# A change to a kernel

A Trainium2 kernel in raw Bass. Each change is traced through the code before it is run; then its result is given, and at the end why.

## The inputs

From the reference program:

~~~python
D_MODEL = 1024
BATCH = 1
SEQ = 1024
DEPTH = 1
HEAD_DIM = 64
POOL_WINDOWS = (2, 4, 8, 16)
POOL_GROUP_DIM = D_MODEL // 16
POOL_DIM = len(POOL_WINDOWS) * POOL_GROUP_DIM
ATTN_GROUPS = ((128, 1), (512, 4), (2048, 16))
N_ATTN_HEADS = (D_MODEL - POOL_DIM) // HEAD_DIM
HEADS_PER_GROUP = N_ATTN_HEADS // len(ATTN_GROUPS)
ATTN_DIM = N_ATTN_HEADS * HEAD_DIM
D_MIX = POOL_DIM + ATTN_DIM
D_IN = POOL_DIM + 3 * ATTN_DIM
D_FF = 64 * int(math.ceil(8 * D_MODEL / (3 * 64)))
RMS_EPS = 1e-6
kernel_name = "hymba_pool_dilated_alibi_macaron"
_drawn_inputs = setup_inputs
def setup_inputs(seed: int = 0) -> dict:
    key = jax.random.key(seed)
    ks = jax.random.split(key, 20)
    f32 = jnp.float32
    def nrm(k, shape, fan_in):
        return jax.random.normal(k, shape, f32) * (fan_in ** -0.5)
    def gain(k, n):
        return 1.0 + 0.02 * jax.random.normal(k, (DEPTH, n), f32)
    return {
        "x": jax.random.normal(ks[0], (BATCH, SEQ, D_MODEL), f32),
        "g_ffn1_pre": gain(ks[1], D_MODEL),
        "w1_gate": nrm(ks[2], (DEPTH, D_MODEL, D_FF), D_MODEL),
        "w1_up": nrm(ks[3], (DEPTH, D_MODEL, D_FF), D_MODEL),
        "w1_down": nrm(ks[4], (DEPTH, D_FF, D_MODEL), D_FF),
        "g_ffn1_post": gain(ks[5], D_MODEL),
        "g_mix_pre": gain(ks[6], D_MODEL),
        "w_in": nrm(ks[7], (DEPTH, D_MODEL, D_IN), D_MODEL),
        "w_pool_lin": nrm(ks[8], (DEPTH, len(POOL_WINDOWS), POOL_GROUP_DIM, POOL_GROUP_DIM), POOL_GROUP_DIM),
        "pool_scale": gain(ks[9], POOL_DIM),
        "w_out": nrm(ks[10], (DEPTH, D_MIX, D_MODEL), D_MIX),
        "g_mix_post": gain(ks[11], D_MODEL),
        "g_ffn2_pre": gain(ks[12], D_MODEL),
        "w2_gate": nrm(ks[13], (DEPTH, D_MODEL, D_FF), D_MODEL),
        "w2_up": nrm(ks[14], (DEPTH, D_MODEL, D_FF), D_MODEL),
        "w2_down": nrm(ks[15], (DEPTH, D_FF, D_MODEL), D_FF),
        "g_ffn2_post": gain(ks[16], D_MODEL),
    }
def setup_inputs(seed=0):
    import zlib
    import numpy as np
    out = dict(_drawn_inputs(seed))
    spreads = {}
    factors = {'g_ffn1_pre': 3.802,
     'g_ffn1_post': 5.631,
     'g_mix_pre': 3.698,
     'pool_scale': 12.003,
     'g_mix_post': 11.96,
     'g_ffn2_pre': 20.5,
     'g_ffn2_post': 36.563}
    for name, (base, spread) in spreads.items():
        noise = np.random.default_rng([zlib.crc32(name.encode()), seed]).standard_normal(out[name].shape)
        drawn = base * np.exp(spread * noise) if base else spread * noise
        out[name] = __import__('jax').numpy.asarray(drawn.astype(out[name].dtype))
    for name, factor in factors.items():
        out[name] = (out[name] * factor).astype(out[name].dtype)
    return out
~~~

## The kernel

This version passes the check below. Parts that the changes do not touch are left out, as marked.

~~~python
from contextlib import ExitStack
import numpy as np
import concourse.bass as bass
from concourse import mybir
F32 = mybir.dt.float32
F32R = mybir.dt.float32r
ALU = mybir.AluOpType
ACT = mybir.ActivationFunctionType
AX = mybir.AxisListType
P = 128
SEQ, D = 1024, 1024
HALF = SEQ // 2
HT = HALF // P
NT = SEQ // P
DT = D // P
FF = 64 * -(-8 * D // (3 * 64))
HEAD = 64
NGROUP, HPG = 3, 4
# ... lines 19 to 21 left out
N_HEADS = NGROUP * HPG
SIDE = 64
# ... lines 24 to 31 left out
GP, PAIRS, PROD, HALF_D = 10, 11, 7, DT // 2
UNITS = 2 * GP
TAIL0 = 2 * P * GP
TAIL = FF - TAIL0 - P
X_T, Y_T, Z_T = range(3)
# ... lines 37 to 39 left out
M_STEPS = len(M_ORDER)
G_STEPS, D_STEPS = M_STEPS + 6, PAIRS * PROD
M_FRONT = 4
M_AT = {nk: m + 3 if m < M_FRONT else m + 6 for m, nk in enumerate(M_ORDER)}
TAIL_AT = {(X_T, 0): 0, (Y_T, 0): 1, (Z_T, 0): 2, (Z_T, 1): 7, (X_T, 1): 8, (Y_T, 1): 9}
TAIL_BANK = {(X_T, 0): 7, (Y_T, 0): 6, (Z_T, 0): 7, (Z_T, 1): 1, (X_T, 1): 5, (Y_T, 1): 1}
# ... lines 46 to 52 left out
T_LIST = [(0, 0), (0, 1), (1, 0), (0, 2), (1, 2), (0, 3), (1, 1), (1, 3)]\
    + [(n, t) for n in range(2, UNITS) for t in (0, 2, 1, 3)]
T_NO = {nt: i + 1 for i, nt in enumerate(T_LIST)}
POST_LIST = [(0, 1), (0, 2), (0, 3), (1, 1), (1, 2), (1, 3), (0, 4), (1, 4), (0, 5), (1, 5)]\
    + [(n, e) for n in range(2, UNITS) for e in range(1, 6)]
POST_NO = {ne: i + 1 for i, ne in enumerate(POST_LIST)}
POSTS = len(POST_LIST)
TURN2_AFTER = {0: 0, 1: 1, 3: 2, 4: 3}
TURN1_BANK, TURN2_BANK = (6, 0, 2, 4), (2, 0, 2, 6)
S_LIST = [(o, i) for o in (OP_S3, OP_S1, OP_S2, OP_S4) for i in range(HT)]
S_NO = {x: i + 1 for i, x in enumerate(S_LIST)}
N_S = len(S_LIST)
B11, B12, B21, B22 = range(4)
# ... lines 66 to 71 stand in the diff
U_SUMS = [(0, "+", 1), (2, "+", 1), (2, "-", 0), (0, "+", 3), (3, "-", 1)]
H_OF = (7, 8, 1, 0, 4, 5, 6)
C11, C12, C21, C22 = range(4)
ACT_EVAC = [((C11, -1.0), (C12, 1.0)), ((C21, -1.0),), (), ((C22, 1.0),), (), (), ()]
DVE_EVAC = [(), (), ((C11, "+"), (C21, "+")), ((C12, "+"),), ((C11, "+"),), ((C21, "+"), (C22, "-")), ((C22, "+"),)]
W_GROUPS = [(0, 1), (1, 2), (2, 5), (5, 8), (8, 11)]
SQ1_AT, Z_AT, NEW_AT, SQ2_AT, NORM_AT = (0, 1, 2, 3), (2, 4, 6, 9), (3, 5, 7, 10), (4, 6, 8, 11), (6, 8, 10, 13)
TURN_AT, TURN_BANK, LO_AT, EVAC_AT = (14, 15, 17, 18), (4, 6, 4, 6), (15, 16, 18, 19), (11, 12, 12, 13)
RING, ST = 6, 6
LAST_PARTS = [(slice(0, D),)] * (HT - 1) + [(slice(0, HALF), slice(HALF, D))]
RAW_SLOTS = 4
IN_UNITS = (POOL_DIM + 3 * N_HEADS * HEAD) // P
OUT_UNITS = DT
OUT_TILES = [(0, 1), (2, 3, 4), (5, 6, 7)]
_sizes = [G_STEPS, D_STEPS, IN_UNITS, IN_UNITS, 3 * OUT_UNITS, G_STEPS, D_STEPS]
_starts = [sum(_sizes[:n]) for n in range(len(_sizes) + 1)]
G0, D0 = [_starts[0], _starts[5]], [_starts[1], _starts[6]]
# ... lines 89 to 91 left out
LATE0 = D_STEPS - LATE
# ... lines 93 to 128 left out
TR_NAT, TR_ROWS, TR_END = (14, 25), 26, 40
# ... lines 130 to 151 left out
def layer_program(nc, io, out, xs1, xs2):
    hd = nc.dram_tensor("hd_dram", (PROD, PAIRS, P, HALF), F32).ap()
    ctx = ExitStack()
    with ctx:
# ... lines 156 to 162 left out
        def sem(name):
            return ctx.enter_context(nc.semaphore(name))
# ... lines 165 to 202 left out
        st_op = over(32, "st_op", [P, ST, D])
# ... lines 204 to 231 left out
        ps = ctx.enter_context(nc.psum_tensor("ps", [P, 8, 512], F32))
# ... lines 233 to 235 left out
        st_in = [sem(f"st_in{n}") for n in range(ST)]
        wd_in = [[sem(f"wd{b}_in{g}") for g in range(len(W_GROUPS))] for b in range(4)]
# ... lines 238 to 242 left out
        lo_done = sem("lo_done")
        used = sem("used")
        t_done = sem("t_done")
        m1_done = sem("m1_done")
        post = sem("post")
        sil_done = sem("sil_done")
        h_done = sem("h_done")
# ... lines 250 to 255 stand in the diff
        mix_dve = sem("mix_dve")
        mix_fin = sem("mix_fin")
        s3_done = sem("s3_done")
        s14_done = sem("s14_done")
        xcopy_done = sem("xcopy_done")
# ... lines 261 to 264 left out
        pad_done = sem("pad_done")
# ... lines 266 to 315 left out
        def wait(eng, s, n):
            if n > 0:
                eng.wait_ge(s, n)
# ... lines 319 to 332 left out
        def d_ops(p, d):
            if p and d in (LATE0, LATE0 + 1):
                return late_ops[d - LATE0][:, 0, :], late_ops[d - LATE0][:, 1, :]
            b = D_SLOT[(d - LATE if p and d > LATE0 else d) % 3]
            return big(b, 0), big(b, 1)
        def d_ahead(p, d):
            if p and d >= LATE0 - 3:
                return LATE_AHEAD.get(d, ())
            return (d + 2,) if d + 2 < D_STEPS else ()
# ... lines 342 to 345 left out
        def g_step(p, n, k):
            return G0[p] + M_AT[n, k] + 1
        def h_operand(x):
            return hst[:, x, :] if x < 4 else u_a[:, x - 4, :] if x < 6 else u_b[:, x - 6, :]
        def tail_operand(x):
            return (u_a[:, 0, :], hst[:, 1, :], u_b[:, 1, :], u_a[:, 1, :], hst[:, 0, :], hst[:, 3, :], hst[:, 2, :],
                    u_b[:, 0, :], u_b[:, 2, :])[x]
        def up_rows(half):
            return up_rows0 if half == 0 else hst[:, 3, :]
# ... lines 355 to 370 stand in the diff
            else:
                wd_ready(eng, p, T_DOWN[q][0], j)
        def y_tile(i):
            return y0[:, i, :] if i < HT else y1[:, i - HT, :]
        def y_at(c, i):
# ... lines 376 to 378 left out
        def d_bank(q, i):
            return D_BANK[q] + i
        def evac_count(table, p, q, i, c):
            n = [HT * sum(map(len, table[:a])) for a in range(PROD + 1)]
            return p * n[-1] + n[q] + len(table[q]) * i + c + 1
        def half0_ready(eng, p, i):
            eng.wait_ge(y_act, evac_count(ACT_EVAC, p, 0, i, 1))
            eng.wait_ge(y_dve, evac_count(DVE_EVAC, p, 4, i, 0))
        def half1_ready(eng, p, i):
            eng.wait_ge(y_act, evac_count(ACT_EVAC, p, 3, i, 0))
            eng.wait_ge(y_dve, evac_count(DVE_EVAC, p, 6, i, 0))
        def s_sum(o, i):
            y = y1 if o in (OP_S2, OP_S3) else y0
            at = slice(0, HALF) if o in (OP_S1, OP_S2) else slice(HALF, D)
            return y[:, i, at]
        def x_split(q, part):
            i = q % NT
            cols = bass.ds(i % HT * P, P)
            if Q_MIX <= q < Q_FFN[1]:
                return [xe[i // HT][:, part, 4 * b:4 * b + 4, cols] for b in (0, 1)]
            ops = (OP_A11, OP_A12) if i < HT else (OP_A21, OP_A22)
            return [xg[:, o, part, :, cols] for o in ops]
        def x_turned(bank, b):
            return ps[:, bank + b, :].rearrange("p (a c) -> p a c", a=HALF_D)
        def x_stored(eng, r):
            eng.wait_ge(x_out[r % 2], 16 * (r // 2 + 1))
        def tr_copied(eng, b):
            on_act = TR_ON_ACT[b]
            eng.wait_ge(tr_act if on_act else tr_dve, sum(1 for a in TR_ON_ACT[:b + 1] if a == on_act))
# ... lines 408 to 437 left out
        def _(sp):
            def load_tail(p, t):
                if p:
                    sp.wait_ge(lo_done, G0[1] + t - RAW_SLOTS + 1)
                dst = raw[:, t, :].rearrange("p (a f) -> p a f", a=DT)
                for c, name in enumerate((("gate",), ("up",), ("gate", "up"))[t]):
                    w = io[f"w{p + 1}_{name}"].rearrange("(a p) f -> p a f", p=P)
                    if t == Z_T:
                        sp.dma_start(dst[:, :, c * TAIL:(c + 1) * TAIL], w[:, :, TAIL0 + P:FF]).then_inc(tail_in[t], 16)
                    else:
                        sp.dma_start(dst, w[:, :, TAIL0:TAIL0 + P]).then_inc(tail_in[t], 16)
            def load_unit(p, n):
                if n < 2:
                    sp.wait_ge(lo_done, G0[p] + 2 + n)
                else:
                    sp.wait_ge(lo_done, max(g_step(p, n - 2, k) for k in range(PROD)))
                w, j = io[f"w{p + 1}_" + ("gate", "up")[n % 2]], n // 2
                sp.dma_start(unit_raw(n), w.rearrange("(a p) f -> p a f", p=P)[:, :, 2 * P * j:2 * P * (j + 1)])\
                  .then_inc(u_loaded[unit_slot(n)], 16)
            def store_tail(p):
                for x in sorted(H_OF):
                    if x < 4:
                        tail_ready(sp, p, x)
                    else:
                        sp.wait_ge(u_done, 5 * PAIRS * p + x - 3)
                    sp.dma_start(hd[H_OF.index(x), 0, :, :], tail_operand(x)).then_inc(h_out, 16)
            def store_h(p, j):
                sp.wait_ge(h_out, 16 * PROD * (PAIRS * p + j + 1))
                for x in sorted(H_OF):
                    if x < 4:
                        sp.wait_ge(h_done, 4 * (GP * p + j) + x + 1)
                    else:
                        sp.wait_ge(u_done, 5 * (PAIRS * p + j + 1) + x - 3)
                    sp.dma_start(hd[H_OF.index(x), j + 1, :, :], h_operand(x)).then_inc(h_out, 16)
# ... lines 472 to 479 left out
                store_h(p, GP - 2)
            def load_operand(p, d):
                q, j = divmod(d, PAIRS)
                if d >= ST:
                    sp.wait_ge(lo_done, D0[p] + d - ST + 1)
# ... lines 485 to 490 stand in the diff
                w, cols = io[f"w{p + 1}_down"], slice(b % 2 * HALF, (b % 2 + 1) * HALF)
                if j0 == 0:
# ... lines 493 to 498 stand in the diff
                sp.dma_start(dst, rows[b // 2]).then_inc(wd_in[b][g], 16)
            def down(p):
                end = G0[p] + G_STEPS
                for d in range(4):
                    load_operand(p, d)
                sp.wait_ge(used, end - 4)
                load_down(p, B22, 0)
                load_down(p, B22, 1)
                load_operand(p, 4)
                load_operand(p, 5)
                sp.wait_ge(used, end - 3)
                for g in (2, 3, 4):
                    load_down(p, B22, g)
                sp.wait_ge(used, end)
                for g in (0, 1):
                    load_down(p, B21, g)
                store_h(p, GP - 1)
                for d in range(ST, D_STEPS):
                    load_operand(p, d)
                    if d in (6, 7, 8):
                        load_down(p, B21, d - 4)
# ... lines 520 to 523 left out
            def load_proj(u, dst, src):
                k = u - IN_U0[0]
                sp.wait_ge(lo_done, D0[0] if k < RAW_SLOTS else u - RAW_SLOTS + 1)
                sp.dma_start(dst(raw[:, k % RAW_SLOTS, :]), src).then_inc(p_loaded[k % RAW_SLOTS], 16)
            def project():
                for hf in (0, 1):
                    for l, col in enumerate(IN_COLS[hf]):
# ... lines 531 to 535 left out
            def load_x0(i):
                sp.dma_start(y_tile(i), io["x"][i * P:(i + 1) * P, :]).then_inc(x0_in[i], 16)
# ... lines 538 to 543 left out
            for ap, name in ((edge[:, :, :], "edge"), (pool_scale[:, :], "pool_scale"), (distance[:, :], "distance")):
                sp.dma_start(ap, io[name]).then_inc(const_in, 16)
# ... lines 546 to 552 left out
            for n, (i, c) in enumerate((i, c) for i in range(HT) for c in LAST_PARTS[i]):
                sp.wait_ge(last_dve, n + 1)
                sp.dma_start(out[HALF + i * P:HALF + (i + 1) * P, c], y1[:, i, c]).then_inc(last_out, 16)
            sp.wait_ge(last_out, 16 * (NT + 1))
        @block.scalar
        def _(act):
# ... lines 559 to 563 left out
            def hi_g(p, m):
                n, k = M_ORDER[m]
                if m >= RING:
                    act.wait_ge(used, g_step(p, *M_ORDER[m - RING]))
                elif p:
                    act.wait_ge(used, G0[1])
                if k in T_AT:
                    act.wait_ge(t_done, len(T_LIST) * p + T_NO[n, T_AT[k]])
                    src = t_tile(n, T_AT[k])
                else:
                    act.wait_ge(u_loaded[unit_slot(n)], 16 * (GP * p + n // 2 + 1))
                    src = w_block(n, {0: B11, 4: B21, 6: B22}[k])
                act.activation(small(m % RING, 0), src, ACT.Copy).then_inc(hi_done, 4 if m == M_FRONT - 1 else 1)
            def hi_d(p, d):
                q, j = divmod(d, PAIRS)
                hi = d_ops(p, d)[0]
                if p and d in (LATE0, LATE0 + 1):
                    act.wait_ge(lo_done, D0[p] + PAIRS * (PROD - 1))
                elif p and d > LATE0:
# ... lines 583 to 590 stand in the diff
                    a = act.activation(hi, src, ACT.Copy)
                else:
                    plain_ready(act, p, q, j)
                    act.activation(hi[:, 0:HALF], src[:, 0:HALF], ACT.Copy)
                    a = act.activation(hi[:, HALF:D], wd_block(T_DOWN[q][0], j), ACT.Copy)
                a.then_inc(hi_done, 1)
            def hi_proj(u):
                k = u - IN_U0[0]
                act.wait_ge(p_loaded[k % RAW_SLOTS], 16 * (k // RAW_SLOTS + 1))
                if u < OUT_U0 + 2:
                    act.wait_ge(used, D0[0] + D_STEPS - 2 + k if k < 2 else u - 1)
# ... lines 602 to 604 left out
                else:
                    act.wait_ge(used, u - 2)
# ... lines 607 to 609 left out
            def x_load(r):
# ... lines 611 to 613 left out
                if r in (0, 1):
                    act.wait_ge(lo_done, D0[0])
                if r in (R_MIX, R_MIX + 1):
                    act.wait_ge(pT_done, NTILES)
                if r in (R_FFN[1], R_FFN[1] + 1):
                    act.wait_ge(lo_done, D0[1])
                if r >= NT:
                    x_stored(act, r - NT)
                src = (io["x"], xs1, xs2)[r // NT]
# ... lines 623 to 664 left out
            def s_hi(p, o):
                for i in range(HT):
# ... lines 667 to 670 left out
                    if i == 0 and o != OP_S3:
                        act.wait_ge(used, G0[p] + TAIL_AT[(Z_T, 1) if o == OP_S1 else (Y_T, 1)] + 1)
# ... lines 673 to 676 left out
            def silu_tail(p, t, half):
                act.wait_ge(used, G0[p] + TAIL_AT[t, half] + 1)
                src, rows = ps[:, TAIL_BANK[t, half], :], P if t == X_T else TAIL
# ... lines 680 to 682 left out
                act.activation(dst[0:rows, :], src[0:rows, :], ACT.Silu).then_inc(tail_act, 1)
                if t == Z_T:
# ... lines 685 to 687 left out
                    act.activation(up_rows(half)[TAIL:P, :], src[TAIL:P, :], ACT.Copy).then_inc(tail_act, 1)
                    act.wait_ge(tail_act, n)
                    act.dma_start(up_rows(half)[0:TAIL, :], up_rows(half)[TAIL:P, :]).then_inc(up_in, 16)
            def keep_m1(p, n):
                act.wait_ge(used, g_step(p, n, 0))
# ... lines 693 to 695 left out
            def silu(p, n, b):
# ... lines 697 to 701 left out
                if b == 0:
                    act.wait_ge(used, g_step(p, n, 4))
# ... lines 704 to 995 left out
        def _(dve):
# ... lines 997 to 1043 left out
            def x_lo(q, bank, copied=False):
# ... lines 1045 to 1047 left out
                hi = x_split(q, 0)
# ... lines 1049 to 1073 left out
            def s_lo(p, o):
                for i in range(HT):
                    dve.wait_ge(shi_done, N_S * p + S_NO[o, i])
                    cols = slice(i * P, (i + 1) * P)
                    dve.tensor_tensor(xg[:, o, 1, :, cols], s_sum(o, i).rearrange("p (a c) -> p a c", a=HALF_D),
                                      xg[:, o, 0, :, cols].bitcast(F32), ALU.subtract).then_inc(slo_done, 1)
            def combine(p, n, e):
# ... lines 1081 to 1083 left out
                dve.wait_ge(used, g_step(p, n, (0, 1, 2, 3, 5, 6)[e]))
# ... lines 1085 to 1105 left out
            def times_up(p, n, b):
                j = n // 2
                dve.wait_ge(sil_done, 4 * (GP * p + j) + b + 1)
                if b == 0:
                    dve.wait_ge(used, g_step(p, n, 4))
# ... lines 1111 to 1116 left out
            def tail_times_up(p, t, half):
                if t == Y_T:
                    dve.wait_ge(used, G0[p] + TAIL_AT[t, half] + 1)
# ... lines 1120 to 1169 left out
            def gate_up(p):
# ... lines 1171 to 1198 left out
                dve.wait_ge(u_done, 5 * PAIRS * (p + 1) - 3)
                for x in (6, 7, 8):
# ... lines 1201 to 1204 left out
                    dve.tensor_tensor(h_operand(x), hst[:, a, :], hst[:, b, :], ALU.add if op == "+" else ALU.subtract)\
                       .then_inc(u_done, 1)
            def evac(p, q, i):
                if DVE_EVAC[q]:
                    if p == 1 and q == PROD - 1 and i < HT - 1:
                        dve.wait_ge(d_fin, 2 * (HT - 1) + i + 1)
                    else:
                        dve.wait_ge(used, D0[p] + PAIRS * (q + 1))
                    if ACT_EVAC[q]:
                        dve.wait_ge(y_act, evac_count(ACT_EVAC, p, q, i, len(ACT_EVAC[q]) - 1))
                for n, (c, sign) in enumerate(DVE_EVAC[q]):
                    for b in range(q):
                        for m, (cb, _) in enumerate(ACT_EVAC[b]):
                            if cb == c:
                                dve.wait_ge(y_act, evac_count(ACT_EVAC, p, b, i, m))
                        for m, (cb, _) in enumerate(DVE_EVAC[b]):
                            if cb == c:
                                dve.wait_ge(y_dve, evac_count(DVE_EVAC, p, b, i, m))
                    y, m = y_at(c, i), ps[:, d_bank(q, i), :]
                    dve.tensor_tensor(y, y, m, ALU.add if sign == "+" else ALU.subtract).then_inc(y_dve, 1)
            def t_ahead(p, q, j):
                dst = wd_block(T_DOWN[q][0], j)
                x, y = (B11, B22) if q == 4 else (B11, B12)
# ... lines 1228 to 1233 stand in the diff
                for d in range(D_STEPS):
                    q, j = divmod(d, PAIRS)
                    for later in d_ahead(p, d) if d else ():
                        lo_d(p, later)
                    if p == 0 and d + 2 >= D_STEPS:
                        lo_proj(IN_U0[0] + d + 2 - D_STEPS)
# ... lines 1240 to 1372 left out
            def joint_softmax():
# ... lines 1374 to 1387 left out
                for c in (0, 1):
                    cols = slice(c * HALF, (c + 1) * HALF)
                    dve.wait_ge(rows_hi, c + 1)
                    dve.tensor_tensor(coef_rows[:, 1, cols], ps[0:N_HEADS, TR_BANK[TR_ROWS + c], :],
                                      coef_rows[:, 0, cols].bitcast(F32), ALU.subtract).then_inc(tr_dve, 1)
# ... lines 1393 to 1406 left out
            def out_x_lo(n):
# ... lines 1408 to 1413 left out
                dve.tensor_tensor(hs_out[1][:, n % 3, 0:c], x, hs_out[0][:, n % 3, 0:c].bitcast(F32), ALU.subtract)\
                   .then_inc(lo_done, 1)
# ... lines 1416 to 1418 left out
            def evac_mix(part):
                for b, i in enumerate(OUT_TILES[part]):
                    if b < len(OUT_TILES[part]) - 1:
                        dve.wait_ge(mix_fin, sum(len(t) - 1 for t in OUT_TILES[:part]) + b + 1)
                    else:
                        dve.wait_ge(used, OUT_U0 + OUT_UNITS * (part + 1))
# ... lines 1425 to 1505 left out
        def _(pool):
            pool.memset(neg_half[:, :], -0.5).then_inc(zeroed, 1)
            pool.wait_ge(zeroed, 1)
            def rstd(ss, ms, r, i, ms_done, n, half):
                f = 4.0 if half else 1.0
                c = slice(i, i + 1)
# ... lines 1512 to 1520 left out
            def gains(post_to, post_of, pre_to=None, pre_of=None):
                if post_of:
                    pool.dma_start(post_to[:, :], io[post_of].to_broadcast([P, D])).then_inc(g_in, 16)
                if pre_of:
                    pool.dma_start(pre_to[:, :], io[pre_of].to_broadcast([P, D])).then_inc(g_in, 16)
            def t_add(p, n, t):
                if n:
                    pool.wait_ge(lo_done, g_step(p, n - 1, T_USER[t]))
# ... lines 1529 to 1531 left out
                if t in (1, 3):
                    pool.wait_ge(t_done, len(T_LIST) * p + T_NO[n, 0 if t == 1 else 1])
                if t in (0, 1) and n:
                    pool.wait_ge(t_done, len(T_LIST) * p + T_NO[n - 1, 1 if t == 0 else 3])
                b = [w_block(n, b) for b in range(4)]
                x, y = ((b[B12], b[B11]), (b[B22], t_tile(n, 0)), (b[B22], b[B12]), (t_tile(n, 1), b[B21]))[t]
                pool.tensor_tensor(t_tile(n, t), x, y, ALU.subtract).then_inc(t_done, 1)
# ... lines 1539 to 1545 stand in the diff
                    tail_ready(pool, p, b)
                    if x == 0:
                        pool.wait_ge(slo_done, N_S * p + S_NO[OP_S2, HT - 1])
                        pool.wait_ge(s14_done, 2 * HT * (p + 1))
                    pool.tensor_tensor(tail_operand(4 + x), tail_operand(a), tail_operand(b),
                                       ALU.add if op == "+" else ALU.subtract).then_inc(u_done, 1)
            def h_sums(p, j):
                for x, (a, op, b) in enumerate(U_SUMS[:2] if j == GP - 1 else U_SUMS):
                    pool.wait_ge(h_done, 4 * (GP * p + j) + max(a, b) + 1)
                    pool.tensor_tensor(h_operand(4 + x), hst[:, a, :], hst[:, b, :],
                                       ALU.add if op == "+" else ALU.subtract).then_inc(u_done, 1)
            def first_steps(p):
                if p:
                    pool.wait_ge(tr_done, TR_END)
                pad(p, 1, tail_operand(3), r2_done, Q_FFN[p] + NT)
# ... lines 1561 to 1567 left out
                pad(p, 2, tail_operand(1), t_done, len(T_LIST) * p + T_NO[0, 3])
                t_add(p, 1, 1)
                tail_sums(p)
                t_add(p, 1, 3)
            def gate_up(p):
                first_steps(p)
                for n in range(2, UNITS):
                    for t in (0, 2, 1, 3):
# ... lines 1576 to 1586 stand in the diff
                    pool.wait_ge(lo_done, D0[p] + d - ST + 1)
# ... lines 1588 to 1593 stand in the diff
                pool.wait_ge(h_out, 16 * PROD * PAIRS * (p + 1))
# ... lines 1595 to 1600 stand in the diff
                        gains(g_post_b, "g_ffn2_post")
                    e = d - 5 * PAIRS
                    if e == 0:
                        pool.wait_ge(g_in, (32, 80)[p])
                    for i in range(HT):
                        if e == SQ1_AT[i] + 1:
# ... lines 1607 to 1609 left out
            def pooling():
# ... lines 1611 to 1618 left out
                for tt in range(2):
                    src, dst = u_pad[:, tt, :], wins[0][:, :]
                    for lvl in range(2 * tt + 2):
# ... lines 1622 to 1625 left out
                        if lvl >= 2 * tt:
                            rows = slice(lvl % 2 * HEAD, (lvl % 2 + 1) * HEAD)
                            mean, u = dst[rows, PAD - s:END - s], u_pad[rows, tt, PAD:END]
                            step(pool.tensor_scalar(mean, mean, 1.0 / w, None, ALU.mult))
                            step(pool.tensor_tensor(mean[:, 0:PAD], mean[:, 0:PAD], edge[rows, tt, 0:PAD], ALU.mult))
                            step(pool.tensor_tensor(mean[:, SEQ - PAD:SEQ], mean[:, SEQ - PAD:SEQ],
                                                    edge[rows, tt, PAD:2 * PAD], ALU.mult))
                            step(pool.tensor_tensor(u, mean, u, ALU.subtract))
# ... lines 1634 to 1642 left out
            def pool_weights():
                pool.wait_ge(used, IN_U0[1])
                pool.memset(sel_w[:, :, :], 0.0).then_inc(zeroed, 1)
                pool.wait_ge(zeroed, 2)
                for n in range(len(POOL_WINDOWS)):
                    a = (n % 2) * HEAD
                    pool.dma_start(sel_w[a:a + HEAD, n // 2, a:a + HEAD], io["w_pool_lin"][n]).then_inc(w_pool_in, 16)
# ... lines 1650 to 1666 left out
            for n in POOL_LO:
                u = OUT_U0 + n
                pool.wait_ge(w_hi_done, n + 1)
                pool.tensor_tensor(big(out_slot(u), 1), raw[:, (u - IN_U0[0]) % RAW_SLOTS, :],
                                   big(out_slot(u), 0).bitcast(F32), ALU.subtract).then_inc(pool_lo, 1)
# ... lines 1672 to 1692 left out
        def _(pe):
            def turn_x(q, bank):
# ... lines 1695 to 1702 left out
                for a in range(DT):
                    mm = pe.transpose(ps[:, bank + a // 4, a % 4 * P:(a % 4 + 1) * P], src[:, a * P:(a + 1) * P],
                                      ident[:, :])
                mm.then_inc(xT_done, 1)
# ... lines 1707 to 1709 left out
            def turn_second(p, i):
# ... lines 1711 to 1724 left out
                for a in range(DT):
                    mm = pe.transpose(ps[:, bank + a // 4, a % 4 * P:(a % 4 + 1) * P], src[:, a * P:(a + 1) * P],
                                      ident[:, :])
                mm.then_inc(xT_done, 1)
            def tail_product(p, t, half):
                s = TAIL_AT[t, half]
                bank = TAIL_BANK[t, half]
                if s == 0:
                    pe.wait_ge(hi_done, G0[p] + 1)
                    pe.wait_ge(xhi_done, Q_FFN[p] + HT)
                elif half == 0:
                    pe.wait_ge(lo_done, G0[p] + t + 1)
# ... lines 1737 to 1749 left out
                hi, lo = (tail_w[t][:, part, :].rearrange("p (a f) -> p a f", a=DT) for part in (0, 1))
                if s == 0:
# ... lines 1752 to 1754 left out
                    pe.wait_ge(lo_done, G0[p] + 1)
# ... lines 1756 to 1759 left out
                    for a in range(DT):
                        x_lo = xg[:, (OP_A11, OP_A12)[a // HALF_D], 1, a % HALF_D, :]
                        mm = pe.matmul(acc, hi[:, a, :], x_lo, start=False, stop=(a == DT - 1))
                    mm.then_inc(used, 1)
                    return
                for a in range(DT):
# ... lines 1766 to 1769 left out
                    mm = pe.matmul(acc, lo[:, a, :], x_hi, start=False, stop=(a == DT - 1))
                mm.then_inc(used, 1)
            def product(p, m):
                n, k = M_ORDER[m]
                bank, slot, o = g_bank(n, k), m % RING, X_OP[k]
                pe.wait_ge(lo_done, g_step(p, n, k))
# ... lines 1776 to 1801 left out
                hi, lo = small(slot, 0), small(slot, 1)
                acc = ps[:, bank, :]
                more = k in (4, 6)
                for a in range(HALF_D):
                    x_hi, x_lo = xg[:, o, 0, a, :], xg[:, o, 1, a, :]
                    pe.matmul(acc, hi[:, a, :], x_hi, start=(a == 0 and not more), stop=False, skip_group_check=more)
                    pe.matmul(acc, hi[:, a, :], x_lo, start=False, stop=False, skip_group_check=more)
                    mm = pe.matmul(acc, lo[:, a, :], x_hi, start=False, stop=(a == HALF_D - 1), skip_group_check=more)
                mm.then_inc(used, 1)
# ... lines 1811 to 1823 left out
            def down(p):
                for d in range(D_STEPS):
# ... lines 1826 to 1831 left out
                    if p == 1 and d >= LATE0:
                        if d == LATE0:
                            last_steps()
                        continue
                    pe.wait_ge(lo_done, D0[p] + d + 1)
                    if d == 0:
                        pe.wait_ge(post, POSTS * p + POST_NO[UNITS - 2, 5])
                        pe.wait_ge(sil_done, 4 * (GP * p + GP - 1) + 1)
# ... lines 1840 to 1845 stand in the diff
                        mm = tile_product(p, d, i)
                        if q == 1 and j == PAIRS - 1 and i < HT - 1:
                            mm.then_inc(d_fin, 1)
                    mm.then_inc(used, 1)
            def bank_left(p, q, i):
                b = (None, None, 1, 0, 2, 3, 4)[q]
                if ACT_EVAC[b]:
                    pe.wait_ge(y_act, evac_count(ACT_EVAC, p, b, i, len(ACT_EVAC[b]) - 1))
                if DVE_EVAC[b]:
                    pe.wait_ge(y_dve, evac_count(DVE_EVAC, p, b, i, len(DVE_EVAC[b]) - 1))
            def tile_product(p, d, i):
                q, j = divmod(d, PAIRS)
                (hi, lo), top = d_ops(p, d), q in ON_TOP
                acc, at = ps[:, d_bank(q, i), :], slice(i * P, (i + 1) * P)
                s_hi, s_lo = hi[:, at], lo[:, at]
                w_hi, w_lo = hi[:, HALF:D], lo[:, HALF:D]
# ... lines 1862 to 1867 stand in the diff
                    tile_product(1, LATE0, i)
                    tile_product(1, LATE0 + 1, i)
                for i in range(HT):
                    for d in range(LATE0 + (2 if i < 2 else 0), D_STEPS):
                        if i == 0:
                            pe.wait_ge(lo_done, D0[1] + d + 1)
                        mm = tile_product(1, d, i)
                        if i == HT - 1:
                            mm.then_inc(used, 1)
                    if i < HT - 1:
                        mm.then_inc(d_fin, 1)
            def weights_by_x(u, half, bank, mid=()):
                pe.wait_ge(lo_done, u + 1)
                hi = big(out_slot(u), 0).rearrange("p (a f) -> p a f", a=DT)
                lo = big(out_slot(u), 1).rearrange("p (a f) -> p a f", a=DT)
                for a in range(DT):
# ... lines 1884 to 1886 left out
                    pe.matmul(ps[:, bank, :], hi[:, a, :], x_hi, start=(a == 0), stop=False)
                    pe.matmul(ps[:, bank, :], hi[:, a, :], x_lo, start=False, stop=False)
                    mm = pe.matmul(ps[:, bank, :], lo[:, a, :], x_hi, start=False, stop=(a == DT - 1))
                mm.then_inc(used, 1)
# ... lines 1891 to 1910 left out
            def turn_v(v):
                if v < 4:
                    g, c, off, last = 0, v, 0, 8
                elif v < 8:
                    g, c, off, last = 0, v - 4, SIDE, 8
                else:
                    g, c, off, last = (v - 4) // 4, v % 4, 0, 8 + 6 * ((v - 4) // 4)
                pe.wait_ge(z_evac, IN_UNITS + last)
# ... lines 1919 to 1924 left out
                for e in range(1 if v == 7 else 2):
                    for w in range(2):
                        k0 = (2 * c + e) * P + off
                        mm = pe.transpose(ps[:, bank, (2 * e + w) * P:(2 * e + w + 1) * P],
                                          vT[:, 2 * g + w, k0:k0 + P], ident[:, :])
                mm.then_inc(tr_done, 1)
# ... lines 1931 to 1942 left out
            def scores(n):
# ... lines 1944 to 1952 left out
                for h in range(HPG):
# ... lines 1954 to 1958 left out
                    mm = pe.matmul(ps[:, s_banks(n) + h % 2, h // 2 * 256:h // 2 * 256 + nk], q[:, T * P:(T + 1) * P],
                                   k_all[r, 2 * g + h // 2, k0:k0 + nk], start=True, stop=True)
                mm.then_inc(s_done, 1)
            def turn(n):
# ... lines 1963 to 1970 left out
                for c in range(len(vs)):
                    for h in range(HPG):
                        mm = pe.transpose(ps[:, 4 + c, h * P:(h + 1) * P], probs[:, n % 2, h, c * P:(c + 1) * P],
                                          ident[:, :])
                mm.then_inc(pT_done, 1)
            def values(n):
# ... lines 1977 to 1985 left out
                for w in (0, 1):
                    for c, v in enumerate(vs):
                        for e in (0, 1):
                            h = 2 * w + e
                            mm = pe.matmul(ps[e * HEAD:(e + 1) * HEAD, 6, w * P:(w + 1) * P], v[:, h * HEAD:(h + 1) * HEAD],
                                           probsT[:, n % 2, c, h * P:(h + 1) * P], start=(c == 0), stop=(c == len(vs) - 1))
                mm.then_inc(pv_done, 1)
            def turn_stat(b):
# ... lines 1994 to 1996 left out
                for T in range(4):
                    n = g * NT + 4 * c + T
                    mm = pe.transpose(ps[0:2 * HPG, bank, T * P:(T + 1) * P],
                                      stats[:, n, :, :].rearrange("p s h -> p (s h)"), ident[:, :])
                mm.then_inc(tr_done, 1)
# ... lines 2002 to 2029 left out
            def turn_back(k):
# ... lines 2031 to 2035 left out
                for j in range(NT):
                    n = j * 2 * HPG
                    mm = pe.transpose(ps[:, bank, n:n + 2 * HPG], rows_[k][:, j * P:(j + 1) * P],
                                      ident[0:2 * HPG, 0:2 * HPG])
                mm.then_inc(tr_done, 1)
            def turn_coefficients():
                pe.wait_ge(coef_done, 1)
                for b in (TR_ROWS, TR_ROWS + 1):
                    bank = tr_bank(b)
                    for T in range(4):
                        mm = pe.transpose(ps[0:N_HEADS, bank, T * P:(T + 1) * P], coef[:, 4 * (b - TR_ROWS) + T, :], ident[:, :])
                    mm.then_inc(tr_done, 1)
            def spread_coefficients(l):
                for c, b in enumerate(SPREAD_IN[l]):
# ... lines 2050 to 2054 left out
                    w, cols = spread_w[:, (l - 2) * P:(l - 1) * P], slice(c * HALF, (c + 1) * HALF)
                    pe.matmul(ps[:, bank, :], w, coef_rows[:, 0, cols], start=True, stop=False)
                    pe.matmul(ps[:, bank, :], w, coef_rows[:, 1, cols], start=False, stop=True).then_inc(tr_done, 1)
            def out_unit(n, only=None):
# ... lines 2059 to 2062 left out
                for m in only or ((1, 0) if n == 0 else range(len(tiles))):
# ... lines 2064 to 2069 left out
                    hi, lo = (h[:, b, m * P:(m + 1) * P] for h in hs_out)
                    for c in (0, 1):
                        acc, cols = ps[:, 2 * m + c, :], slice(c * HALF, (c + 1) * HALF)
                        pe.matmul(acc, hi, big(b, 0)[:, cols], start=(l == 0), stop=False)
                        pe.matmul(acc, hi, big(b, 1)[:, cols], start=False, stop=False)
                        mm = pe.matmul(acc, lo, big(b, 0)[:, cols], start=False, stop=(l == OUT_UNITS - 1))
# ... lines 2076 to 2109 left out
def constants():
# ... lines 2111 to 2117 left out
    for lvl, w in enumerate(POOL_WINDOWS):
        rows, tt = slice(lvl % 2 * HEAD, (lvl % 2 + 1) * HEAD), lvl // 2
# ... lines 2120 to 2125 left out
def kernel(**inputs):
# ... lines 2127 to 2138 left out
    io = {n: nc.dram_tensor(f"in_{n}_dram", a.shape, F32, kind="ExternalInput").ap() for n, a in arrays.items()}
# ... lines 2140 to 2145 left out
~~~

## The check

Each version is built for the chip and then run in the instruction-level simulator with its race detector on. The run must end, and the outputs must be finite and agree with the reference within bounds. A version can fail by a data race, a semaphore race, a deadlock, NaN or inf, wrong values, a read of memory that it has not written, or a refusal by the build. The simulator fills memory that was never written with NaN and refuses most reads of bytes that still belong to an earlier tile.

## Change 1, to the kernel above

~~~diff
--- before.py
+++ after.py
@@ -66,6 +66,7 @@
 T_DOWN = [(B22,), (B21, "+", B22), (B21, "-", B11), (B12, "-", B22), (B21,), (B11,), (B12,)]
 D_BANK = (4, 0, 0, 4, 0, 4, 0)
 ON_TOP = (2, 6)
+HALF_ROWS = (0, 1, 2)
 SUM_AT = [sum(1 for t in T_DOWN[:q] if len(t) == 3) for q in range(PROD + 1)]
 D_SUMS = SUM_AT[-1] * PAIRS
 AHEAD = {4: 0, 6: 1}
@@ -250,6 +251,7 @@
         u_done = sem("u_done")
         t2_done = sem("t2_done")
         ahead_done = sem("ahead_done")
+        top_done = sem("top_done")
         y_act = sem("y_act")
         y_dve = sem("y_dve")
         mix_act = sem("mix_act")
@@ -355,16 +357,21 @@
         def tail_ready(eng, p, x):
             eng.wait_ge(tail_done, 4 * p + (1, 3, 4, 2)[x])
             if x in (1, 3):
-                eng.wait_ge(pad_done, 4 * p + (2 if x == 1 else 1))
+                eng.wait_ge(pad_done, 3 * p + (2 if x == 1 else 1))
         def wd_block(b, j):
             if b == B12:
                 return wd12[0][:, j, :] if j < 5 else wd12[1][:, j - 5, :]
             return wd[b][:, j, :]
         def wd_ready(eng, p, b, j):
             g = next(n for n, (a, e) in enumerate(W_GROUPS) if a <= j < e)
-            eng.wait_ge(wd_in[b][g], 16 * (p + 1))
-            if j == 0 and b in (B21, B22):
-                eng.wait_ge(pad_done, 4 * p + (3 if b == B22 else 4))
+            eng.wait_ge(wd_in[b][g], (32 if j == 0 and b in (B21, B22) else 16) * (p + 1))
+        def wd22_padded(eng, p):
+            eng.wait_ge(pad_done, 3 * p + 3)
+        def half_rows(d):
+            return d % PAIRS == 0 and d // PAIRS in HALF_ROWS
+        def st_count(p, d):
+            return 16 * sum((1 + half_rows(d2) + (d2 == 2 * PAIRS)) for p2 in (0, 1) for d2 in range(D_STEPS)
+                            if (p2, d2) <= (p, d) and d2 % ST == d % ST)
         def plain_ready(eng, p, q, j):
             if q in AHEAD:
                 eng.wait_ge(ahead_done, PAIRS * (2 * p + AHEAD[q]) + j + 1)
@@ -485,6 +492,13 @@
                 else:
                     sp.wait_ge(used, G0[p] + G_STEPS - (5 if d < 4 else 4))
                 sp.wait_ge(h_out, 16 * PROD * (PAIRS * p + j + 1))
+                if half_rows(d):
+                    sp.dma_start(st_op[0:TAIL, d % ST, 0:HALF], hd[q, j, 0:TAIL, :]).then_inc(st_in[d % ST], 16)
+                    sp.dma_start(st_op[TAIL:P, d % ST, 0:HALF], hd[q, j, 0:TAIL, :]).then_inc(st_in[d % ST], 16)
+                    if q == 2:
+                        sp.dma_start(st_op[TAIL:P, d % ST, HALF:D], io[f"w{p + 1}_down"][TAIL0:TAIL0 + TAIL, 0:HALF])\
+                          .then_inc(st_in[d % ST], 16)
+                    return
                 sp.dma_start(st_op[:, d % ST, 0:HALF], hd[q, j, :, :]).then_inc(st_in[d % ST], 16)
             def load_down(p, b, g):
                 j0, j1 = W_GROUPS[g]
@@ -493,6 +507,8 @@
                     rows = (P, TAIL)[b // 2]
                     r0 = TAIL0 + b // 2 * P
                     sp.dma_start(wd_block(b, 0)[0:rows, :], w[r0:r0 + rows, cols]).then_inc(wd_in[b][g], 16)
+                    if rows == TAIL:
+                        sp.dma_start(wd_block(b, 0)[TAIL:P, :], w[r0:r0 + rows, cols]).then_inc(wd_in[b][g], 16)
                     return
                 dst = wd12[j0 // 5][:, j0 % 5:j0 % 5 + j1 - j0, :] if b == B12 else wd[b][:, j0:j1, :]
                 rows = w[2 * P * (j0 - 1):2 * P * (j1 - 1), cols].rearrange("(j h p) c -> h p j c", h=2, p=P)
@@ -583,8 +599,7 @@
                     act.wait_ge(used, D0[p] + d - LATE + 1)
                 else:
                     act.wait_ge(used, G0[p] + G_STEPS - 4 + 2 * d if d < 3 else D0[p] + d - 2)
-                act.wait_ge(st_in[d % ST], 16 * sum(1 for p2 in (0, 1) for d2 in range(D_STEPS)
-                                                    if (p2, d2) <= (p, d) and d2 % ST == d % ST))
+                act.wait_ge(st_in[d % ST], st_count(p, d))
                 src = st_op[:, d % ST, :]
                 if len(T_DOWN[q]) == 3:
                     act.wait_ge(t2_done, D_SUMS * p + SUM_AT[q] * PAIRS + j + 1)
@@ -1228,6 +1243,8 @@
                 dve.wait_ge(t2_done, D_SUMS * p + SUM_AT[2 if q == 4 else 3] * PAIRS + j + 1)
                 wd_ready(dve, p, x, j)
                 wd_ready(dve, p, y, j)
+                if q == 4 and j == 0:
+                    wd22_padded(dve, p)
                 dve.tensor_tensor(dst, wd_block(x, j), wd_block(y, j), ALU.add)\
                    .then_inc(ahead_done, 1)
             def down(p):
@@ -1539,7 +1556,7 @@
             def pad(p, no, ap, last, count):
                 pool.wait_ge(last, count)
                 pool.memset(ap[TAIL:P, :], 0.0).then_inc(pad_done, 1)
-                pool.wait_ge(pad_done, 4 * p + no)
+                pool.wait_ge(pad_done, 3 * p + no)
             def tail_sums(p):
                 for x, (a, op, b) in enumerate(U_SUMS):
                     tail_ready(pool, p, a)
@@ -1576,11 +1593,7 @@
                         t_add(p, n, t)
                     if n % 2 == 0:
                         h_sums(p, n // 2 - 1)
-                pool.wait_ge(used, G0[p] + G_STEPS - 4)
-                pad(p, 3, wd_block(B22, 0), t_done, len(T_LIST) * (p + 1))
                 h_sums(p, GP - 1)
-                pool.wait_ge(used, G0[p] + G_STEPS - 3)
-                pad(p, 4, wd_block(B21, 0), u_done, 5 * PAIRS * (p + 1))
             def t_down(p, d):
                 q, j = divmod(d, PAIRS)
                 if d >= ST:
@@ -1588,6 +1601,19 @@
                 x, op, y = T_DOWN[q]
                 wd_ready(pool, p, x, j)
                 wd_ready(pool, p, y, j)
+                if half_rows(d) and q == 2:
+                    pool.wait_ge(st_in[d % ST], st_count(p, d))
+                    top, low = slice(0, TAIL), slice(TAIL, P)
+                    pool.tensor_tensor(st_op[top, d % ST, HALF:D], wd_block(x, j)[top, :], wd_block(y, j)[top, :],
+                                       ALU.subtract).then_inc(top_done, 1)
+                    pool.wait_ge(t2_done, D_SUMS * p + PAIRS)
+                    pool.wait_ge(top_done, p + 1)
+                    pool.tensor_tensor(st_op[low, d % ST, HALF:D], wd_block(x, j)[low, :], st_op[low, d % ST, HALF:D],
+                                       ALU.subtract).then_inc(t2_done, 1)
+                    pool.wait_ge(t2_done, D_SUMS * p + PAIRS + 1)
+                    return
+                if j == 0 and q == 3:
+                    wd22_padded(pool, p)
                 pool.tensor_tensor(st_op[:, d % ST, HALF:D], wd_block(x, j), wd_block(y, j),
                                   ALU.add if op == "+" else ALU.subtract).then_inc(t2_done, 1)
             def down(p):
@@ -1595,6 +1621,9 @@
                 for d in range(D_STEPS):
                     if d + 4 < D_STEPS and len(T_DOWN[(d + 4) // PAIRS]) == 3:
                         t_down(p, d + 4)
+                    if d + 4 == PAIRS:
+                        pool.wait_ge(lo_done, D0[p] + 1)
+                        pad(p, 3, wd_block(B22, 0), t2_done, D_SUMS * p + 1)
                     if d == 2 * PAIRS and p == 0:
                         gains(g_post_b, "g_ffn1_post", g_pre_b, "g_mix_pre")
                     elif d == 2 * PAIRS:
@@ -1840,6 +1869,14 @@
                     if d == PAIRS:
                         pe.wait_ge(post, POSTS * (p + 1))
                         pe.wait_ge(h_done, 4 * (GP * p + GP - 1) + 1)
+                    if half_rows(d):
+                        for i in (0, 2):
+                            if q >= 2:
+                                bank_left(p, q, i)
+                                bank_left(p, q, i + 1)
+                            mm = half_row_products(p, d, i)
+                        mm.then_inc(used, 1)
+                        continue
                     for i in range(HT):
                         if j == 0 and q >= 2:
                             bank_left(p, q, i)
@@ -1862,6 +1899,14 @@
                 pe.matmul(acc, s_hi, w_hi, start=(j == 0 and not top), stop=False, skip_group_check=top)
                 pe.matmul(acc, s_hi, w_lo, start=False, stop=False, skip_group_check=top)
                 return pe.matmul(acc, s_lo, w_hi, start=False, stop=(j == PAIRS - 1), skip_group_check=top)
+            def half_row_products(p, d, i):
+                q = d // PAIRS
+                (hi, lo), top = d_ops(p, d), q in ON_TOP
+                for s, w, first, last in ((hi, hi, True, False), (hi, lo, False, False), (lo, hi, False, False)):
+                    for e, r in enumerate((slice(0, TAIL), slice(TAIL, P))):
+                        mm = pe.matmul(ps[:, d_bank(q, i + e), :], s[r, (i + e) * P:(i + e + 1) * P], w[r, HALF:D],
+                                       start=first and not top, stop=last, skip_group_check=top)
+                return mm
             def last_steps():
                 pe.wait_ge(lo_done, D0[1] + LATE0 + 2)
                 for i in (0, 1):
~~~

### Trace

1. Hunks in order.
- `HALF_ROWS = (0, 1, 2)`; new semaphore `top_done`.
- `tail_ready`: stride of `pad_done` goes 4 to 3. `wd_ready`: 32 per layer for block 0 of B21/B22, no pad wait. New `wd22_padded`, `half_rows`, `st_count`.
- `load_operand`: for half-row steps, `hd` rows 0:TAIL go to both partition halves of `st_op`; q == 2 adds a third DMA into `st_op[TAIL:P, slot, HALF:D]`.
- `load_down`: second copy of the tail rows into `wd_block(b, 0)[TAIL:P]`.
- `hi_d`: waits `st_count(p, d)`.
- `t_ahead`: waits `wd22_padded` for q 4, j 0.
- `pad`: stride 3. Pads 3 and 4 leave `gate_up` with their `used` waits.
- `t_down`: split path for d 22; q 3, j 0 waits for the pad. Pool `down`: pad 3 after `t_down(p, 11)`.
- PE `down`: half-row branch, `half_row_products`, banks `d_bank(q, i + e)`.

2. Numbers. FF = 64·43 = 2752, TAIL0 = 2560, TAIL = 2752−2560−128 = 64. PAIRS = 11, D_STEPS = 77, ST = 6, D_SUMS = 33. Half-row steps are d = 0, 11, 22, in slots 0, 5, 4.

3. Is dropping half the contraction algebraically valid?
- q 0 uses B22, whose tail has 64 rows; its former low half was zero.
- q 1 uses B21+B22, both 64 rows.
- q 2 uses B21−B11, and B11 has 128 rows. Its h operand is `H_OF[2]` = 1, and `tail_operand(1)` is padded by `pad(p, 2, tail_operand(1), ...)`, so its rows 64:128 are zero.

In all three only rows 0:64 contribute. q 3 uses B12−B22 with a full B12 and stays on the old path. Valid.

4. Are both partition halves filled with the same operands?
- Low h half: `hd[q, j, 0:TAIL, :]`, the same source as the top.
- q 0 weights: the low half of B22 is the second DMA from `w[r0:r0 + rows, cols]`, ending at row 2560+128+64 = 2752, in bounds.
- q 1: one full tensor_tensor over 128 partitions adds two duplicated blocks, giving the duplicated sum, provided B22 is not yet zeroed.
- q 2, top: B21[0:64] − B11[0:64].
- q 2, low: B21's copy minus `st_op[low]`, loaded from `[TAIL0:TAIL0 + TAIL, 0:HALF]`, which is B11's first 64 rows and columns.

The sign is subtract in both halves. Equal.

5. Can pad 3 zero B22 too early or too late?
- The Pool loop at d = 7 runs `t_down(p, 11)`, then waits `lo_done` D0+1, then memsets and waits. Before the memset, `pad` waits `t2_done` ≥ 33p+1, which is exactly the increment of `t_down(p, 11)`, so the sum has finished reading.
- The other reader of the duplicate is step 0, through `hi_d` and the split's low part. `lo_done` D0+1 covers the latter. The wait of `lo_d` on `hi_done` is in left-out lines, but lo is computed from hi.
- Readers needing zeros: `t_down(p, 33)` and `t_ahead` q 4, j 0. Both wait `pad_done` ≥ 3p+3.
- Pads per layer are now numbers 1, 2, 3; layer 1 starts at 4 = 3+1, matching `tail_ready`.

No cycle: `t_ahead` already waits `t2_done` 33p+12, which Pool produces after this pad.

6. B21 is never zeroed now. Does anybody need it zero? `t_down(11)` and `t_down(22)` use the duplicate. q 4 reads the block after `t_ahead` wrote B11+B22 over all 128 partitions. That write waits `t2_done` ≥ 33p+12, incremented by the low instruction, which itself waits `top_done` ≥ p+1. Both halves' reads of B21 are therefore ordered before the overwrite.

7. Semaphore totals.
- Two DMAs on `wd_in[b][0]` give 32 per layer, and waits ask for 32(p+1). Group 0 is (0, 1), so no other j shares it.
- `st_in`: slot 0 after d 0 is 32, then 48 at d 6. Slot 4 gets d 4, 10, 16 (48), then three DMAs at 22, reaching 96. `st_count` adds 1+1+1 for d 22, also 96. Slot 5 gets d 5 (16), then d 11 two (48); the formula agrees.

The Trainium skill's DMA page warns that two in-flight transfers sharing a semaphore make intermediate values meaningless. Every printed wait here asks for the full total, and for d ≥ ST the DMAs of a slot's next step are issued only after `lo_done` ≥ D0+d−ST+1. Closed.

8. Slot reuse by the third DMA. It writes `st_op[64:128, 4, HALF:D]`, last used by d 16, whose sum was written by Pool and read by ACT and DVE. SP has waited `lo_done` ≥ D0+17. Pool then waits `st_in` 96 (layer 0) before its in-place subtract. `hi_d(22)` waits both `st_count` and `t2_done` 33p+12. Ordered.

9. Pool instruction neighbours. The low instruction waits `t2_done` ≥ 33p+11, then `top_done`. After it, 33p+12 is waited, so increments cannot mix. Top operands all start at partition 0 and low ones at 64; no PSUM operand is involved. The wait for `st_in` at Pool d = 18 needs `lo_done` 17, whose sums were issued earlier. No cycle in the printed lines.

10. Do the removed Pool waits on `used` expose anything? `h_sums(p, GP - 1)` preceded pad 4 but followed pad 3 and its `used` wait. Its own condition is `h_done` for j = 9, the same guard as every middle j without that wait. The guard on `h_out` inside `times_up` is left out. Later, Pool `down` waits `h_out` 16·7·11(p+1). The low-half DMA of B22/B21 uses the same columns and the same SP waits (`end - 4`, `end`) as the top-half DMA.

11. PE. For i = 0 the pair writes banks B and B+1, for i = 2 banks B+2 and B+3. Could two row tiles write one bank together, the collision the Trainium skill's PSUM page warns of? Rows 0:64 always go to bank i and rows 64:128 to bank i+1, through all three terms, so never in one bank. The next full-row step starts at bank B+0 after B+2 and B+3 were last written.

12. Accumulation flags. For q 0 and 1, `first` is true only for hi·hi, once per bank, so each bank is opened once; later terms have start=False. For q 2, start is false and it accumulates on product 1, as ON_TOP does. `stop` is never set at j = 0, as in `tile_product`. K = 64 at partition 64 is a legal start, and both operands share it.

13. `used` rises once, on the last matmul. The Trainium skill's TensorE page says matmuls complete in program order even across row tiles, so it covers the others. `d_fin` applies only at j = 10, so the `continue` loses nothing. `bank_left(i + 1)` is taken earlier, but nothing was signalled between tiles of one step, so no new cycle. The late path begins after d 22: `hi_d` ties LATE0 to product 6's operands.

14. Weighing. The riskiest new access is the zeroing of B22's duplicate beside its two readers; it is closed by `pool.wait_ge(lo_done, D0[p] + 1)` and the `t2_done` wait inside `pad`. Next come the paired row tiles, closed by `d_bank(q, i + e)`. What remains is unseen: other waits on `pad_done` or `st_in` in left-out lines. The forecast is a pass.

Verdict before the run: it passes the check (chance of passing: 85 in 100).

### Result

The version passed the check. It also gave the right result on a Trainium2 chip.

## Why change 1 passed

A near version failed with a data race:

~~~text
RaceCondition: Serialization hazard (Pool instruction with Q7 core 4 reading SBUF partitions 64-79 then Pool instruction with Q7 core 0 reading SBUF partitions 64-79): the earlier instruction is Pool instruction #168 and engine Pool is only synchronized with Pool instructions through #163 when the current instruction issues; two Q7 cores both reading, or both writing, the same 16 SBUF partitions at the same time can corrupt data and hang the Pool engine (seen on trn2 hardware). Make the Pool engine wait for the earlier instruction's completion before it issues the current one.
Earlier instruction:
[cut]
~~~

From that version to this one:

~~~diff
--- before.py
+++ after.py
@@ -252,4 +252,5 @@
         t2_done = sem("t2_done")
         ahead_done = sem("ahead_done")
+        top_done = sem("top_done")
         y_act = sem("y_act")
         y_dve = sem("y_dve")
@@ -1604,7 +1605,11 @@
                     pool.wait_ge(st_in[d % ST], st_count(p, d))
                     top, low = slice(0, TAIL), slice(TAIL, P)
-                    pool.tensor_tensor(st_op[top, d % ST, HALF:D], wd_block(x, j)[top, :], wd_block(y, j)[top, :], ALU.subtract)
+                    pool.tensor_tensor(st_op[top, d % ST, HALF:D], wd_block(x, j)[top, :], wd_block(y, j)[top, :],
+                                       ALU.subtract).then_inc(top_done, 1)
+                    pool.wait_ge(t2_done, D_SUMS * p + PAIRS)
+                    pool.wait_ge(top_done, p + 1)
                     pool.tensor_tensor(st_op[low, d % ST, HALF:D], wd_block(x, j)[low, :], st_op[low, d % ST, HALF:D],
                                        ALU.subtract).then_inc(t2_done, 1)
+                    pool.wait_ge(t2_done, D_SUMS * p + PAIRS + 1)
                     return
                 if j == 0 and q == 3:
~~~

The easiest place to break is the low half of the split sum in `t_down(p, 22)`. Its operands start at partition 64, so Q7 core 0 serves partitions 64-79. The preceding full-width sums start at partition 0, so their core 4 serves those same partitions.

The near version had no wait between them that covers the last of those sums. Its message names core 4 and then core 0, both reading 64-79, with Pool synchronized only through #163, short of the earlier instruction #168, when the later one issues. The printed part does not name the instructions: #168 is likely a full-width product 1 sum, and the later one the low-half sum. The top half cannot be the core 4 party, since it covers partitions 0-63 with cores 0 to 3.

The differing line `pool.wait_ge(t2_done, D_SUMS * p + PAIRS)` requires 33p+11, the completion of all eleven product 1 sums. The later wait for `PAIRS + 1` holds the next full-width sum behind the low half. The `top_done` wait puts the top half's reads before the `t2_done` increment that `t_ahead` relies on before overwriting B21.

The deciding rule comes from the message: two cores may not both read, or both write, the same 16 partitions at once. The Trainium skill's GPSIMD page adds that consecutive Pool instructions are no barrier between cores, though its example is a read after a write. The new `memset` of B22 from partition 64 is held by `t2_done` before it and `pad_done` after it.

The trace in hindsight. The forecast was right. Steps 5 and 6 close the B22 and B21 data hazards, and steps 11 and 12 the PSUM ones. No step states a falsehood. Step 9 quotes the deciding waits, but gives only "so increments cannot mix"; it never compares the cores of a start-0 operand with those of a start-64 operand, and step 14 ranks other places as riskiest. The real risk was therefore closed in code but not in the reasoning. Recounted: 33p+11, 33p+12, and `st_in` 96 for slot 4 all hold. Step 10 leaned on left-out lines for the `h_out` guard, and step 13 on the left-out value of `LATE`. The pass settles the doubt about unseen `pad_done` and `st_in` waits for this check.

To carry over. When a Pool instruction is split into partition slices with different start partitions, map each slice's Q7 cores from its own start, and look for a completion wait or an explicit drain on both sides wherever a different core of an earlier or later Pool instruction reads the same 16 partitions that the slice reads, or writes the same 16 partitions that the slice writes.
